# Two-layer encoder: windowed grouped-query attention, spatial gating and convolutional gated feed-forward

A Trainium2 kernel in Tile, and a series of changes to it. Each change is traced through the code, then its result is given.

The kernel keeps the residual stream in `xr` and runs `DEPTH` 2 layers over 256 rows, with transposed activations held in 43 slots of tag `sl`. Weights arrive on the SP queue into three `raw` slots. ScalarE and VectorE split them into high and low F32R parts, and TensorE accumulates three partial products per block in PSUM. Each row's inverse RMS is applied after its matmul, through `r1`, `ra`, `rs` and the tables from `as_rows`; `attend` is a generator whose five steps are interleaved with the weight chunks. Some small transposes are queued in `waiting` and issued by `let_in` in the middle of a later matmul block. Order between engines comes from the tracked reads and writes of each tile, and the slot counts bound how far loads run ahead.

## The reference

~~~python
import jax, jax.numpy as jnp
from jax import lax
import numpy as np
D_MODEL = 2048
BATCH = 1
SEQ = 256
DEPTH = 2
HEAD_DIM = 128
ATTN_WIDTH = D_MODEL // 2
N_Q_HEADS = ATTN_WIDTH // HEAD_DIM
N_KV_HEADS = max(1, N_Q_HEADS // 4)
GQA_GROUP = N_Q_HEADS // N_KV_HEADS
KV_WIDTH = N_KV_HEADS * HEAD_DIM
WINDOW = 128
BLOCK = 128
GMLP_WIDTH = D_MODEL - ATTN_WIDTH
GMLP_HEAD_DIM = 128
N_GMLP_HEADS = GMLP_WIDTH // GMLP_HEAD_DIM
CHUNK = 128
IN_WIDTH = ATTN_WIDTH + 2 * KV_WIDTH + 2 * GMLP_WIDTH
D_FF = 5632
CONV_WIDTH = 3
ROPE_THETA = 10000.0
EPS = 1e-6
MASK_VALUE = -1e30
kernel_name = "hybrid_window_gqa_sgu_convffn_encoder"
def rms_norm(x, g):
    xf = x.astype(jnp.float32)
    y = xf * lax.rsqrt(jnp.mean(xf * xf, axis=-1, keepdims=True) + EPS)
    return (y * g.astype(jnp.float32)).astype(x.dtype)
def layer_norm(x, g, b):
    xf = x.astype(jnp.float32)
    mu = jnp.mean(xf, axis=-1, keepdims=True)
    xc = xf - mu
    y = xc * lax.rsqrt(jnp.mean(xc * xc, axis=-1, keepdims=True) + EPS)
    return (y * g.astype(jnp.float32) + b.astype(jnp.float32)).astype(x.dtype)
def rope_tables(seq):
    inv_freq = ROPE_THETA ** (-jnp.arange(0, HEAD_DIM, 2, dtype=jnp.float32) / HEAD_DIM)
    ang = jnp.arange(seq, dtype=jnp.float32)[:, None] * inv_freq[None, :]
    return jnp.cos(ang), jnp.sin(ang)
def apply_rope(x, cos, sin):
    xf = x.astype(jnp.float32)
    x1, x2 = jnp.split(xf, 2, axis=-1)
    c = cos[None, :, None, :]
    s = sin[None, :, None, :]
    return jnp.concatenate([x1 * c - x2 * s, x2 * c + x1 * s], axis=-1).astype(x.dtype)
def banded_window_attention(q, k, v, sink):
    B, S, _, D = q.shape
    nb = S // BLOCK
    qb = q.reshape(B, nb, BLOCK, N_KV_HEADS, GQA_GROUP, D)
    def band(t):
        tp = jnp.pad(t, ((0, 0), (BLOCK, BLOCK), (0, 0), (0, 0)))
        tp = tp.reshape(B, nb + 2, BLOCK, N_KV_HEADS, D)
        return jnp.concatenate([tp[:, :-2], tp[:, 1:-1], tp[:, 2:]], axis=2)
    kb, vb = band(k), band(v)
    s = jnp.einsum('bnqhgd,bnkhd->bnhgqk', qb, kb).astype(jnp.float32) * (D ** -0.5)
    blk = jnp.arange(nb)[:, None, None]
    q_pos = blk * BLOCK + jnp.arange(BLOCK)[None, :, None]
    k_pos = blk * BLOCK - BLOCK + jnp.arange(3 * BLOCK)[None, None, :]
    valid = (jnp.abs(k_pos - q_pos) <= WINDOW) & (k_pos >= 0) & (k_pos < S)
    s = jnp.where(valid[None, :, None, None], s, MASK_VALUE)
    sk = sink.astype(jnp.float32).reshape(N_KV_HEADS, GQA_GROUP)[None, None, :, :, None, None]
    m = jnp.maximum(jnp.max(s, axis=-1, keepdims=True), sk)
    p = jnp.exp(s - m)
    probs = p / (jnp.sum(p, axis=-1, keepdims=True) + jnp.exp(sk - m))
    out = jnp.einsum('bnhgqk,bnkhd->bnqhgd', probs.astype(v.dtype), vb)
    return out.reshape(B, S, N_Q_HEADS * D)
def chunked_spatial_gating(u, v, ln_g, ln_b, w_s, b_s):
    B, S, _ = u.shape
    nc = S // CHUNK
    vn = layer_norm(v, ln_g, ln_b).reshape(B, nc, CHUNK, N_GMLP_HEADS, GMLP_HEAD_DIM)
    f = jnp.einsum('hpq,bcqhd->bcphd', w_s, vn) + b_s.T[None, None, :, :, None]
    return u * f.reshape(B, S, GMLP_WIDTH)
def depthwise_conv_centred(h, w, b):
    S = h.shape[1]
    half = CONV_WIDTH // 2
    hp = jnp.pad(h, ((0, 0), (half, half), (0, 0)))
    out = b
    for t in range(CONV_WIDTH):
        out = out + hp[:, t:t + S] * w[t]
    return out
def conv_gated_ffn(h, w_up, conv_w, conv_b, w_down):
    a = depthwise_conv_centred(h @ w_up, conv_w, conv_b)
    g, u = jnp.split(a, 2, axis=-1)
    return (jax.nn.silu(g) * u) @ w_down
def setup_inputs(seed: int = 0) -> dict:
    key = jax.random.key(seed)
    ks = jax.random.split(key, 20)
    f32 = jnp.float32
    nrm = lambda k, shape, scale: jax.random.normal(k, shape, f32) * scale
    res_scale = (2.0 * DEPTH) ** -0.5
    return {
        "x": jax.random.normal(ks[0], (BATCH, SEQ, D_MODEL), f32),
        "norm1_g": 1.0 + nrm(ks[1], (DEPTH, D_MODEL), 0.02),
        "w_in": nrm(ks[2], (DEPTH, D_MODEL, IN_WIDTH), D_MODEL ** -0.5),
        "q_norm_g": 1.0 + nrm(ks[3], (DEPTH, HEAD_DIM), 0.02),
        "k_norm_g": 1.0 + nrm(ks[4], (DEPTH, HEAD_DIM), 0.02),
        "sink": nrm(ks[5], (DEPTH, N_Q_HEADS), 0.5),
        "sgu_ln_g": 1.0 + nrm(ks[6], (DEPTH, GMLP_WIDTH), 0.02),
        "sgu_ln_b": nrm(ks[7], (DEPTH, GMLP_WIDTH), 0.02),
        "w_s": nrm(ks[8], (DEPTH, N_GMLP_HEADS, CHUNK, CHUNK), 0.5 * CHUNK ** -0.5),
        "b_s": 1.0 + nrm(ks[9], (DEPTH, N_GMLP_HEADS, CHUNK), 0.02),
        "attn_out_g": 1.0 + nrm(ks[10], (DEPTH, ATTN_WIDTH), 0.02),
        "sgu_out_g": 1.0 + nrm(ks[11], (DEPTH, GMLP_WIDTH), 0.02),
        "w_o": nrm(ks[12], (DEPTH, D_MODEL, D_MODEL), D_MODEL ** -0.5 * res_scale),
        "norm2_g": 1.0 + nrm(ks[13], (DEPTH, D_MODEL), 0.02),
        "w_up": nrm(ks[14], (DEPTH, D_MODEL, 2 * D_FF), D_MODEL ** -0.5),
        "conv_w": nrm(ks[15], (DEPTH, CONV_WIDTH, 2 * D_FF), CONV_WIDTH ** -0.5),
        "conv_b": nrm(ks[16], (DEPTH, 2 * D_FF), 0.01),
        "w_down": nrm(ks[17], (DEPTH, D_FF, D_MODEL), D_FF ** -0.5 * res_scale),
    }
def reference(x, norm1_g, w_in, q_norm_g, k_norm_g, sink, sgu_ln_g, sgu_ln_b, w_s, b_s,
              attn_out_g, sgu_out_g, w_o, norm2_g, w_up, conv_w, conv_b, w_down):
    B, S, _ = x.shape
    cos, sin = rope_tables(S)
    splits = [ATTN_WIDTH, ATTN_WIDTH + KV_WIDTH, ATTN_WIDTH + 2 * KV_WIDTH,
              ATTN_WIDTH + 2 * KV_WIDTH + GMLP_WIDTH]
    for l in range(DEPTH):
        h = rms_norm(x, norm1_g[l])
        q, k, v, gu, gv = jnp.split(h @ w_in[l], splits, axis=-1)
        q = apply_rope(rms_norm(q.reshape(B, S, N_Q_HEADS, HEAD_DIM), q_norm_g[l]), cos, sin)
        k = apply_rope(rms_norm(k.reshape(B, S, N_KV_HEADS, HEAD_DIM), k_norm_g[l]), cos, sin)
        v = v.reshape(B, S, N_KV_HEADS, HEAD_DIM)
        attn = banded_window_attention(q, k, v, sink[l])
        sgu = chunked_spatial_gating(jax.nn.gelu(gu), jax.nn.gelu(gv),
                                     sgu_ln_g[l], sgu_ln_b[l], w_s[l], b_s[l])
        mixed = jnp.concatenate([rms_norm(attn, attn_out_g[l]), rms_norm(sgu, sgu_out_g[l])], axis=-1)
        x = x + mixed @ w_o[l]
        x = x + conv_gated_ffn(rms_norm(x, norm2_g[l]), w_up[l], conv_w[l], conv_b[l], w_down[l])
    return x
_drawn_inputs = setup_inputs
def setup_inputs(seed=0):
    import zlib
    import numpy as np
    out = dict(_drawn_inputs(seed))
    spreads = {}
    factors = {'norm1_g': 3.239,
     'q_norm_g': 8.0,
     'k_norm_g': 8.0,
     'sink': 8.0,
     'sgu_ln_g': 8.0,
     'sgu_ln_b': 8.0,
     'b_s': 7.399,
     'attn_out_g': 6.052,
     'sgu_out_g': 6.297,
     'norm2_g': 5.563,
     'conv_b': 8.0}
    for name, (base, spread) in spreads.items():
        noise = np.random.default_rng([zlib.crc32(name.encode()), seed]).standard_normal(out[name].shape)
        drawn = base * np.exp(spread * noise) if base else spread * noise
        out[name] = __import__('jax').numpy.asarray(drawn.astype(out[name].dtype))
    for name, factor in factors.items():
        out[name] = (out[name] * factor).astype(out[name].dtype)
    return out
~~~

## The kernel

This version passes the check below.

~~~python
from contextlib import ExitStack
import concourse.bass as bass
import concourse.tile as tile
from concourse import mybir
from concourse.masks import make_identity
from concourse._compat import with_exitstack
F32 = mybir.dt.float32
F32R = mybir.dt.float32r
AF = mybir.ActivationFunctionType
ALU = mybir.AluOpType
AX = mybir.AxisListType
P = 128
D = 2048
SEQ = 256
DEPTH = 2
DFF = 5632
HD = 128
NQ = 8
EPS = 1e-6
MASKED = -1e30
NK = D // P
NF = DFF // P
W = 512
KB = 4
UW = 256
UB = 8
AHEAD = 100000
WARM = 9
C_N1, C_AG, C_SG, C_N2, C_CW = 0, 16, 24, 32, 48
N_COL = 48 + 4 * 2 * NF
R_QG, R_KG, R_SINK, R_LG, R_LB, R_BS = 0, 128, 256, 264, 264 + 1024, 264 + 2048
@with_exitstack
def encoder(ctx: ExitStack, tc: tile.TileContext, xT, x, w_in, w_gu, w_o, w_up, w_down, wsT, pcol, prow, rope, out):
    nc = tc.nc
    pool = lambda name, bufs, **kw: ctx.enter_context(tc.tile_pool(name=name, bufs=bufs, **kw))
    const = pool("const", 1)
    lay = pool("lay", 2)
    slots = pool("slots", 43)
    rowp = pool("rowp", 4)
    evp = pool("evp", 4)
    rawp = pool("rawp", 3)
    hip = pool("hip", 4)
    lop = pool("lop", 4)
    scr = pool("scr", 4)
    small = pool("small", 2)
    mmp = pool("mmp", 3, space=bass.MemoryType.PSUM)
    tpp = pool("tpp", 2, space=bass.MemoryType.PSUM)
    def sl(shape, dt=F32):
        return slots.tile(shape, dt, tag="sl", name="sl")
    def row(tag):
        return rowp.tile([P, W], F32, tag=tag, name=tag)
    def ev():
        return evp.tile([P, 2, SEQ], F32, tag="ev", name="ev")
    def sc(shape):
        return scr.tile(shape, F32, tag="sc", name="sc")
    def st(shape, tag):
        return small.tile(shape, F32, tag=tag, name=tag)
    def mm():
        return mmp.tile([P, 2, W], F32, tag="mm", name="mm")
    def tp(shape):
        return tpp.tile(shape, F32, tag="tp", name="tp")
    xr = const.tile([P, 2, D], F32, tag="xr", name="xr")
    def urgent():
        return tc.high_priority(offset=AHEAD)
    def load_first(dst, src):
        tc.keep_in_program_order(nc.sync.dma_start(dst, src))
    with urgent():
        pc = lay.tile([P, N_COL], F32, tag="pc", name="pc")
        nc.scalar.dma_start(pc[:, :C_CW], pcol[0, :, :C_CW])
    ones = const.tile([P, P], F32, tag="ones", name="ones")
    with urgent():
        nc.vector.memset(ones, 1.0)
        warm = tp([P, P])
        for _ in range(WARM):
            nc.tensor.matmul(warm, ones, ones, start=True, stop=True)
        xs = [sl([P, 2, SEQ]) for _ in range(2)]
        first_raws = [rawp.tile([P, 4 * W], F32, tag="raw", name="raw") for _ in range(2)]
        for k in range(KB):
            load_first(xs[k // 2][:, k % 2, :], xT[:, k, :])
            load_first(first_raws[0][:, k * W : (k + 1) * W], w_in[0, 2, :, k * W : (k + 1) * W])
        for k in range(KB):
            load_first(first_raws[1][:, k * W : (k + 1) * W], w_in[0, 0, :, k * W : (k + 1) * W])
    mhalf = const.tile([P, 8], F32, tag="mhalf", name="mhalf")
    nc.scalar.activation(mhalf, ones[:, :8], AF.Copy, scale=-0.5)
    def lo_part(lo, part, hi):
        nc.vector.tensor_tensor(out=lo, in0=part, in1=hi.bitcast(F32), op=ALU.subtract)
    def split_weights(src, loaded=None, later=None):
        n = src.shape[-1]
        with urgent():
            raw = loaded
            if raw is None:
                raw = rawp.tile([P, 4 * W], F32, tag="raw", name="raw")
                nc.sync.dma_start(raw[:, :n], src)
            step = 2 * W if loaded is None else W
            his, los = [], []
            for h in range(0, n, 2 * W):
                hi = hip.tile([P, 2 * W], F32R, tag="hi", name="hi")
                lo = lop.tile([P, 2 * W], F32R, tag="lo", name="lo") if later is None else None
                for a in range(0, 2 * W, step):
                    part = raw[:, h + a : h + a + step]
                    cs = slice(a, a + step)
                    nc.scalar.activation(hi[:, cs], part, AF.Copy)
                    if later is None:
                        lo_part(lo[:, cs], part, hi[:, cs])
                    else:
                        later.append((part, hi[:, cs]))
                his.append(hi)
                los.append(lo)
        return his, los
    def split_later(later):
        los = []
        with urgent():
            for part, hi in later:
                lo = lop.tile([P, 2 * W], F32R, tag="lo", name="lo")
                lo_part(lo, part, hi)
                los.append(lo)
        return los
    def latest(engine=mybir.EngineType.PE):
        return next(i for i in reversed(nc.cur_bb.bb.instructions) if i.engine == engine)
    waiting = []
    def let_in():
        while waiting:
            with tc.issue_after(latest()), urgent():
                waiting.pop(0)()
    def rows_by_cols(ps, acts, src, first, last, raw=None, apart=False):
        his, los = split_weights(src, raw)
        def product(m, kk, part):
            cs = slice(kk % 2 * W, (kk % 2 + 1) * W)
            w = (his if part < 2 else los)[kk // 2][:, cs]
            nc.tensor.matmul(
                ps[m], acts[kk][:, part % 2, m * P : (m + 1) * P], w,
                start=first and kk == 0 and part == 0, stop=last and kk == KB - 1 and part == 2,
            )
        if apart:
            for m in range(2):
                for kk in range(KB):
                    for part in range(3):
                        product(m, kk, part)
            return
        for kk in range(KB):
            for m in range(2):
                product(m, kk, 0)
                product(m, kk, 1)
            for m in range(2):
                product(m, kk, 2)
            if kk == 1:
                let_in()
    def unit(acts, w):
        ps = mm()
        his, los = [], []
        for b in range(0, NK, UB):
            h, lo = split_weights(w[:, b * UW : (b + UB) * UW])
            his += h
            los += lo
        def tile_of(tiles, k, i):
            c = k % KB * UW + i * P
            return tiles[k // KB][:, c : c + P]
        for k in range(NK):
            for i in range(2):
                x1 = acts[k].rearrange("p a b -> p (a b)")
                nc.tensor.matmul(ps[:, i, :], tile_of(his, k, i), x1, start=k == 0, stop=False)
            if k == 5:
                let_in()
        for i in range(2):
            for k in range(NK):
                nc.tensor.matmul(
                    ps[:, i, :SEQ], tile_of(los, k, i), acts[k][:, 0, :], start=False, stop=k == NK - 1
                )
        return ps
    def pair(acts, ws):
        pss, his, los, later = [mm(), mm()], [], [], []
        for n, w in enumerate(ws):
            hs = []
            for b in range(0, len(acts), UB):
                h, lo = split_weights(w[:, b * UW : (b + UB) * UW], later=later if n else None)
                hs += h
                los += lo if n == 0 else []
            for k in range(len(acts)):
                for i in range(2):
                    c = k % KB * UW + i * P
                    x1 = acts[k].rearrange("p a b -> p (a b)")
                    nc.tensor.matmul(pss[n][:, i, :], hs[k // KB][:, c : c + P], x1, start=k == 0, stop=False)
        for n in range(2):
            los = split_later(later) if n else los
            for k in range(len(acts)):
                for i in range(2):
                    c = k % KB * UW + i * P
                    nc.tensor.matmul(
                        pss[n][:, i, :SEQ], los[k // KB][:, c : c + P], acts[k][:, 0, :], start=False, stop=k == len(acts) - 1
                    )
        return pss
    def joined(ps):
        with urgent():
            rest = ev()
            nc.scalar.copy(rest, ps[:, :, SEQ:])
            s = ev()
            nc.vector.tensor_tensor(out=s, in0=ps[:, :, :SEQ], in1=rest, op=ALU.add)
        return s
    def split_act(src, g):
        t = sl([P, 2, SEQ], F32R)
        nc.scalar.activation(t[:, 0, :], src, AF.Copy, scale=g)
        nc.vector.scalar_tensor_tensor(
            out=t[:, 1, :], in0=src, scalar=g, in1=t[:, 0, :].bitcast(F32), op0=ALU.mult, op1=ALU.subtract
        )
        return t
    def split_plain(src):
        t = sl([P, 2, SEQ], F32R)
        nc.scalar.activation(t[:, 0, :], src, AF.Copy)
        nc.vector.tensor_tensor(out=t[:, 1, :], in0=src, in1=t[:, 0, :].bitcast(F32), op=ALU.subtract)
        return t
    def parts(src, shape):
        hi, lo = sl(shape, F32R), sl(shape, F32R)
        nc.scalar.activation(hi, src, AF.Copy)
        nc.vector.tensor_tensor(out=lo, in0=src, in1=hi.bitcast(F32), op=ALU.subtract)
        return hi, lo
    def matmul3(out, a, b, start=True, stop=True):
        nc.tensor.matmul(out, a[0], b[0], start=start, stop=False)
        nc.tensor.matmul(out, a[0], b[1], start=False, stop=False)
        nc.tensor.matmul(out, a[1], b[0], start=False, stop=stop)
    def add_squares(acc, src, first):
        if first:
            nc.scalar.activation(acc, src, AF.Square)
        else:
            junk = sc([P, 2, SEQ])
            nc.scalar.activation(junk, src, AF.Square)
            nc.vector.tensor_tensor(out=acc, in0=acc, in1=junk, op=ALU.add)
    def inv_rms(sums, n, tag, width, r=None):
        v = st([P, width], tag + "v")
        nc.vector.tensor_scalar(v, sums, 1.0 / n, EPS, op0=ALU.mult, op1=ALU.add)
        r = st([P, width], tag + "r") if r is None else r
        nc.gpsimd.tensor_tensor(out=r, in0=v, in1=mhalf[:, :width], op=ALU.pow)
        return r
    def inv_rms_cols(acc, n, tag):
        nc.vector.tensor_tensor(out=acc[:, 0, :], in0=acc[:, 0, :], in1=acc[:, 1, :], op=ALU.add)
        got = st([P, 2], tag + "r")
        def turned():
            t = tp([P, 2, P])
            for m in range(2):
                nc.tensor.transpose(t[:, m, :], acc[:, 0, m * P : (m + 1) * P], ident)
            v = st([P, 2], tag + "s")
            nc.vector.tensor_reduce(out=v, in_=t, axis=AX.X, op=ALU.add)
            inv_rms(v, n, tag, 2, got)
        waiting.append(turned)
        return got
    def sum_squares(ssq, c):
        for m in range(2):
            junk = sc([P, W])
            nc.scalar.activation(junk, xr[:, m, c * W : (c + 1) * W], AF.Square, accum_out=ssq[:, m, c : c + 1])
    def inv_rms_rows(ssq, tag):
        v = st([P, 2], tag + "s")
        nc.vector.tensor_reduce(out=v, in_=ssq, axis=AX.X, op=ALU.add)
        return inv_rms(v, D, tag, 2)
    def as_rows(r):
        rb = lay.tile([P, SEQ], F32, tag="rb", name="rb")
        def turned():
            t = tp([P, SEQ])
            for m in range(2):
                nc.tensor.transpose(t[:, m * P : (m + 1) * P], r[:, m : m + 1].to_broadcast([P, P]), ident)
            nc.scalar.copy(rb, t)
        waiting.append(turned)
        return rb
    def layer_params(l, eng):
        pc = lay.tile([P, N_COL], F32, tag="pc", name="pc")
        eng.dma_start(pc[:, :C_CW], pcol[l, :, :C_CW])
        return pc
    def layer_params_rest(l, pc, eng):
        qk = lay.tile([P, 264], F32, tag="qk", name="qk")
        eng.dma_start(qk, prow[l : l + 1, 0:264].partition_broadcast(P))
        eng.dma_start(pc[:, C_CW:], pcol[l, :, C_CW:])
        return qk
    def rope_tables(qk, ropes):
        tabs = []
        for g0 in (R_QG, R_KG):
            t = sl([P, 2, 2, HD])
            for m in range(2):
                nc.vector.tensor_tensor(out=t[:, 0, m, :], in0=ropes[:, 0, m, :], in1=qk[:, g0 : g0 + HD], op=ALU.mult)
                for a, b in ((0, 64), (64, 0)):
                    nc.vector.tensor_tensor(
                        out=t[:, 1, m, a : a + 64],
                        in0=ropes[:, 1, m, a : a + 64],
                        in1=qk[:, g0 + b : g0 + b + 64],
                        op=ALU.mult,
                    )
            tabs.append(t)
        nsink = lay.tile([P, NQ], F32, tag="nsink", name="nsink")
        nc.vector.tensor_scalar_mul(nsink, qk[:, R_SINK : R_SINK + NQ], -1.0)
        return tabs, nsink
    def gating_tables(l):
        ws = [sl([P, 4, P]) for _ in range(2)]
        for i in range(2):
            nc.sync.dma_start(ws[i], wsT[l, :, 4 * i : 4 * i + 4, :])
        rows = []
        for r0 in (R_LG, R_LB, R_BS):
            for i in range(2):
                t = sl([P, W])
                nc.sync.dma_start(t, prow[l : l + 1, r0 + i * W : r0 + (i + 1) * W].partition_broadcast(P))
                rows.append(t)
        return ws, rows
    def rotate(rows, m, nh, tab):
        v = rows.rearrange("p (h d) -> p h d", d=HD)
        a = sl([P, nh, HD])
        nc.vector.tensor_tensor(
            out=a, in0=v, in1=tab[:, 0, m, :].unsqueeze(1).to_broadcast([P, nh, HD]), op=ALU.mult
        )
        b = sl([P, nh, HD])
        for lo, hi in ((0, 64), (64, 0)):
            nc.vector.tensor_tensor(
                out=b[:, :, lo : lo + 64],
                in0=v[:, :, hi : hi + 64],
                in1=tab[:, 1, m, lo : lo + 64].unsqueeze(1).to_broadcast([P, nh, 64]),
                op=ALU.mult,
            )
        nc.vector.tensor_tensor(out=a, in0=a, in1=b, op=ALU.add)
        return a
    def head_squares(rows, nh, ms):
        sq = sc([P, nh * HD])
        nc.scalar.activation(sq, rows, AF.Square)
        nc.vector.tensor_reduce(out=ms, in_=sq.rearrange("p (h d) -> p h d", d=HD), axis=AX.X, op=ALU.add)
    def gained(tiles, g0, pc):
        return [split_act(t[:, i, :], pc[:, g0 + 2 * j + i : g0 + 2 * j + i + 1]) for j, t in enumerate(tiles) for i in range(2)]
    def attend(g, ps, r, kT, v, tab, qk, nsink, acc, pc, outs):
        ms = st([P, 2, 4], "qms")
        rot = []
        for m in range(2):
            q = row("q")
            with urgent():
                nc.scalar.activation(q, ps[:, m, :], AF.Copy, scale=r[:, m : m + 1])
            head_squares(q, 4, ms[:, m, :])
            rot.append(rotate(q, m, 4, tab))
        qr = inv_rms(ms.rearrange("p a b -> p (a b)"), HD, "q", 8)
        qs = st([P, 8], "qs")
        nc.vector.tensor_scalar_mul(qs, qr, HD**-0.5)
        yield
        qT = []
        for h in range(0, 4, 2):
            t = tp([P, 2, SEQ])
            for i in range(2):
                for m in range(2):
                    nc.tensor.transpose(t[:, i, m * P : (m + 1) * P], rot[m][:, h + i, :], ident)
            pq = parts(t, [P, 2, SEQ])
            qT += [[v[:, i, :] for v in pq] for i in range(2)]
        yield
        nmx = st([P, 4, 2], "nmx")
        scores = []
        for h in range(4):
            t = tp([P, 2, SEQ])
            s = sl([P, 2, SEQ])
            for m in range(2):
                matmul3(t[:, m, :], [v[:, m * P : (m + 1) * P] for v in qT[h]], [v[:, g, :] for v in kT])
            for m in range(2):
                nc.vector.scalar_tensor_tensor(
                    out=s[:, m, :],
                    in0=t[:, m, :],
                    scalar=qs[:, 4 * m + h : 4 * m + h + 1],
                    in1=mask[:, m, :],
                    op0=ALU.mult,
                    op1=ALU.add,
                )
            nc.vector.tensor_reduce(out=nmx[:, h, :], in_=s, axis=AX.X, op=ALU.max, negate=True)
            scores.append(s)
        sink = qk[:, R_SINK + 4 * g : R_SINK + 4 * g + 4].unsqueeze(2).to_broadcast([P, 4, 2])
        nsk = nsink[:, 4 * g : 4 * g + 4].unsqueeze(2).to_broadcast([P, 4, 2])
        nm = st([P, 4, 2], "nm")
        nc.vector.tensor_tensor(out=nm, in0=nmx, in1=nsk, op=ALU.min)
        es = st([P, 4, 2], "es")
        nc.vector.tensor_tensor(out=es, in0=nm, in1=sink, op=ALU.add)
        rs = st([P, 4, 2], "rs")
        for h in range(4):
            for m in range(2):
                nc.scalar.activation(
                    scores[h][:, m, :], scores[h][:, m, :], AF.Exp, bias=nm[:, h, m : m + 1], accum_out=rs[:, h, m : m + 1]
                )
        nc.scalar.activation(es, es, AF.Exp)
        nc.vector.tensor_tensor(out=rs, in0=rs, in1=es, op=ALU.add)
        rec = st([P, 4, 2], "rec")
        nc.vector.reciprocal(rec, rs)
        for pr in range(2):
            yield
            for i in range(2):
                h = 2 * pr + i
                for m in range(2):
                    nc.vector.tensor_scalar_mul(scores[h][:, m, :], scores[h][:, m, :], rec[:, h, m : m + 1])
            pT = []
            for b in range(2):
                t = tp([P, 2, SEQ])
                for i in range(2):
                    for m in range(2):
                        nc.tensor.transpose(
                            t[:, i, m * P : (m + 1) * P], scores[2 * pr + i][:, m, b * P : (b + 1) * P], ident
                        )
                pT.append(parts(t.rearrange("p a b -> p (a b)"), [P, W]))
            t = tp([P, W])
            for b in range(2):
                matmul3(t, [w[:, g * HD : (g + 1) * HD] for w in v[b]], pT[b], b == 0, b == 1)
            o = sl([P, 2, SEQ])
            nc.scalar.copy(o.rearrange("p a b -> p (a b)"), t)
            add_squares(acc, o, g == 0 and pr == 0)
            outs.extend(gained([o], C_AG + 4 * g + 2 * pr, pc))
        yield
    qk = None
    ident = const.tile([P, P], F32, tag="ident", name="ident")
    make_identity(nc, ident)
    mask = const.tile([P, 2, SEQ], F32, tag="mask", name="mask")
    nc.gpsimd.memset(mask, 0.0)
    nc.gpsimd.affine_select(
        out=mask[:, 0, P:], in_=mask[:, 0, P:], compare_op=ALU.is_ge, fill=MASKED,
        base=0, pattern=[[-1, P]], channel_multiplier=1,
    )
    nc.gpsimd.affine_select(
        out=mask[:, 1, :P], in_=mask[:, 1, :P], compare_op=ALU.is_ge, fill=MASKED,
        base=0, pattern=[[1, P]], channel_multiplier=-1,
    )
    params = (pc, qk)
    hT = []
    def next_rows(c, gain, pcs):
        def turned():
            for j in (2 * c, 2 * c + 1):
                t = tp([P, 2, SEQ])
                for i in range(2):
                    for m in range(2):
                        nc.tensor.transpose(
                            t[:, i, m * P : (m + 1) * P], xr[:, m, (2 * j + i) * P : (2 * j + i + 1) * P], ident
                        )
                for i in range(2):
                    g = gain + 2 * j + i
                    hT.append(split_act(t[:, i, :], pcs[:, g : g + 1]))
        waiting.append(turned)
    def first_rows(b):
        with urgent():
            for j in (2 * b, 2 * b + 1):
                if b:
                    t = sl([P, 2, SEQ])
                    nc.sync.dma_start(t, xT[:, 2 * j : 2 * j + 2, :])
                else:
                    t = xs[j]
                for i in range(2):
                    c = C_N1 + 2 * j + i
                    hT.append(split_act(t[:, i, :], pc[:, c : c + 1]))
    def residual(ps, c, r=None):
        with urgent():
            for m in range(2):
                to = xr[:, m, c * W : (c + 1) * W]
                if r is None:
                    nc.vector.tensor_tensor(out=to, in0=ps[m], in1=to, op=ALU.add)
                else:
                    nc.vector.scalar_tensor_tensor(
                        out=to, in0=ps[m], scalar=r[:, m : m + 1], in1=to, op0=ALU.mult, op1=ALU.add
                    )
    ssq = st([P, 2, 4], "ssq")
    NB = NK // KB
    for l in range(DEPTH):
        pc, qk = params
        acts = hT
        def in_rows(ps, c, b):
            src = w_in[l, c, :, b * KB * W : (b + 1) * KB * W]
            raw = first_raws.pop(0) if l == 0 and first_raws else None
            rows_by_cols(ps, acts[b * KB : b * KB + KB], src, b == 0, b == NB - 1, raw)
        psk, psq = mm(), mm()
        for b in range(NB):
            if l == 0:
                first_rows(b)
                with tc.issue_after(latest(mybir.EngineType.Activation)):
                    if b == 1:
                        ropes = const.tile([P, 2, 2, HD], F32, tag="ropes", name="ropes")
                        nc.scalar.dma_start(ropes, rope)
                        qk = layer_params_rest(0, pc, nc.scalar)
                    if b == 2:
                        for m in range(2):
                            nc.scalar.dma_start(xr[:, m, :], x[:, m, :])
            if b == NB - 1:
                if l == 0:
                    for c in range(4):
                        sum_squares(ssq, c)
                tabs, nsink = rope_tables(qk, ropes)
                r1 = inv_rms_rows(ssq, "x")
            in_rows([psk[:, m, :] for m in range(2)], 2, b)
            if l == 0:
                in_rows([psq[:, m, :] for m in range(2)], 0, b)
        r1b = as_rows(r1)
        if l:
            for b in range(NB):
                in_rows([psq[:, m, :] for m in range(2)], 0, b)
        acca = sl([P, 2, SEQ])
        atts = []
        kms = st([P, 2, 2], "kms")
        kv = []
        for m in range(2):
            t = sl([P, W])
            with urgent():
                nc.scalar.activation(t, psk[:, m, :], AF.Copy, scale=r1[:, m : m + 1])
            head_squares(t[:, : 2 * HD], 2, kms[:, m, :])
            kv.append(t)
        rk = inv_rms(kms.rearrange("p a b -> p (a b)"), HD, "k", 4)
        krot = []
        for m in range(2):
            a = rotate(kv[m][:, : 2 * HD], m, 2, tabs[1])
            nc.vector.tensor_tensor(
                out=a, in0=a, in1=rk[:, 2 * m : 2 * m + 2].unsqueeze(2).to_broadcast([P, 2, HD]), op=ALU.mult
            )
            krot.append(a)
        vs = [parts(kv[m][:, 2 * HD :], [P, 2 * HD]) for m in range(2)]
        kT = []
        def turned_keys():
            t = tp([P, 2, SEQ])
            for h in range(2):
                for m in range(2):
                    nc.tensor.transpose(t[:, h, m * P : (m + 1) * P], krot[m][:, h, :], ident)
            kT.extend(parts(t, [P, 2, SEQ]))
        def chunk(c, steps):
            t = mm()
            ps = [t[:, m, :] for m in range(2)]
            for b in range(NB):
                in_rows(ps, c, b)
                for step in steps[b]:
                    step()
            return t
        def group_steps(g, ps):
            it = attend(g, ps, r1, kT, vs, tabs[0], qk, nsink, acca, pc, atts)
            return lambda: next(it)
        first = group_steps(0, psq)
        first()
        ps = chunk(1, [[turned_keys], [first], [], [first]] if l else [[], [], [turned_keys], [first]])
        second = group_steps(1, ps)
        second()
        ws, lrows = gating_tables(l)
        vn = []
        stats = st([P, 2, 2, 6], "bns")
        for i in range(2):
            between = [[[first], [first, second], [first], [second]], [[], [second], [], [second]]]
            if l:
                between[0] = [[first], [second], [first], [second]]
            ps = chunk(3 + i, between[i])
            for m in range(2):
                t = row("vn")
                with urgent():
                    nc.scalar.activation(t, ps[:, m, :], AF.Copy, scale=r1[:, m : m + 1])
                nc.scalar.activation(t, t, AF.Gelu_apprx_tanh)
                nc.vector.bn_stats(out=stats[:, m, i, :], in_=t)
                vn.append(t)
        mv = st([P, 2, 2], "mv")
        for m in range(2):
            nc.vector.bn_aggr(out=mv[:, m, :], in_=stats[:, m, :, :])
        var = st([P, 2], "lnv")
        nc.vector.tensor_scalar_add(var, mv[:, :, 1], EPS)
        rstd = st([P, 2], "lnr")
        nc.gpsimd.tensor_tensor(out=rstd, in0=var, in1=mhalf[:, :2], op=ALU.pow)
        r1b2 = r1b.unsqueeze(1).to_broadcast([P, 2, SEQ])
        sg, fs = [], []
        def gated(u):
            s = joined(unit(acts, w_gu[l, u]))
            with urgent():
                nc.vector.tensor_tensor(out=s, in0=s, in1=r1b2, op=ALU.mult)
                t = sl([P, 2, SEQ])
                nc.scalar.activation(t, s, AF.Gelu_apprx_tanh)
            sg.append(t)
        def spatial(u):
            i, a = u // 2, 2 * (u % 2)
            f = tp([P, 2, SEQ])
            for h in range(2):
                for m in range(2):
                    nc.tensor.matmul(
                        f[:, h, m * P : (m + 1) * P],
                        vn[2 * i + m][:, (a + h) * P : (a + h + 1) * P],
                        ws[i][:, a + h, :],
                        start=True,
                        stop=True,
                    )
            s = sl([P, 2, SEQ])
            bs = lrows[4 + i].rearrange("p (h q) -> p h q", q=P)
            for m in range(2):
                ms = slice(m * P, (m + 1) * P)
                nc.vector.tensor_tensor(out=s[:, :, ms], in0=f[:, :, ms], in1=bs[:, a : a + 2, :], op=ALU.add)
            fs.append(s)
        accs = sl([P, 2, SEQ])
        for i in range(2):
            for m in range(2):
                t = vn[2 * i + m]
                nc.vector.tensor_scalar(t, t, mv[:, m, 0:1], rstd[:, m : m + 1], op0=ALU.subtract, op1=ALU.mult)
                nc.vector.tensor_tensor(out=t, in0=t, in1=lrows[i], op=ALU.mult)
                nc.vector.tensor_tensor(out=t, in0=t, in1=lrows[2 + i], op=ALU.add)
        def gate(u):
            with urgent():
                nc.vector.tensor_tensor(out=sg[u], in0=sg[u], in1=fs[u], op=ALU.mult)
                add_squares(accs, sg[u], u == 0)
        gated(0)
        ra = inv_rms_cols(acca, D // 2, "a")
        gated(1)
        for u in range(2):
            spatial(u)
            gate(u)
        gated(2)
        for u in range(2, 4):
            spatial(u)
        gate(2)
        gated(3)
        gate(3)
        with urgent():
            gates = gained(sg, C_SG, pc)
        hT = []
        ssq = st([P, 2, 4], "ssq")
        def out_rows(half, c, r):
            t = mm()
            ps = [t[:, m, :] for m in range(2)]
            for b in range(2):
                src = w_o[l, c, :, (half * 2 + b) * KB * W : (half * 2 + b + 1) * KB * W]
                rows_by_cols(ps, (atts, gates)[half][b * KB : b * KB + KB], src, b == 0, b == 1)
            residual(ps, c, r)
        for c in range(4):
            if c == 2:
                rs = inv_rms_cols(accs, D // 2, "s")
            out_rows(0, c, ra)
        for c in range(4):
            out_rows(1, c, rs)
            next_rows(c, C_N2, pc)
            sum_squares(ssq, c)
        acts2 = hT
        r2b2 = []
        more = l + 1 < DEPTH
        if more:
            pc1 = layer_params(l + 1, nc.sync)
            params = (pc1, layer_params_rest(l + 1, pc1, nc.sync))
        def convolved(ps, ch):
            s = joined(ps)
            nc.vector.tensor_tensor(out=s, in0=s, in1=r2b2[0], op=ALU.mult)
            t = sc([P, 2, SEQ])
            for i in range(2):
                col = lambda j: pc[:, C_CW + j * 2 * NF + ch + i : C_CW + j * 2 * NF + ch + i + 1]
                nc.scalar.activation(t[:, i, :], s[:, i, :], AF.Identity, bias=col(3), scale=col(1))
                nc.vector.scalar_tensor_tensor(
                    out=t[:, i, 1:], in0=s[:, i, : SEQ - 1], scalar=col(0), in1=t[:, i, 1:], op0=ALU.mult, op1=ALU.add
                )
                nc.vector.scalar_tensor_tensor(
                    out=t[:, i, : SEQ - 1], in0=s[:, i, 1:], scalar=col(2), in1=t[:, i, : SEQ - 1], op0=ALU.mult, op1=ALU.add
                )
            return t
        for f0, f1 in ((0, 24), (24, NF)):
            ys = []
            for f in range(f0, f1, 2):
                y = sl([P, 2, SEQ])
                if f == 0:
                    ps = unit(acts2, w_up[l, f // 2])
                    r2b2.append(as_rows(inv_rms_rows(ssq, "y")).unsqueeze(1).to_broadcast([P, 2, SEQ]))
                    ps2 = unit(acts2, w_up[l, NF // 2])
                else:
                    ps, ps2 = pair(acts2, [w_up[l, f // 2], w_up[l, (NF + f) // 2]])
                nc.scalar.activation(y, convolved(ps, f), AF.Silu)
                t = convolved(ps2, NF + f)
                nc.vector.tensor_tensor(out=y, in0=y, in1=t, op=ALU.mult)
                for i in range(2):
                    ys.append(split_plain(y[:, i, :]))
            last = f1 == NF
            if last and more:
                hT = []
                ssq = st([P, 2, 4], "ssq")
            for c in range(4):
                end = last and not more and c == 3
                ps = [tp([P, W]) for _ in range(2)] if end else (lambda t: [t[:, m, :] for m in range(2)])(mm())
                for k in range(f0, f1, KB):
                    src = w_down[l, c, :, k * W : (k + KB) * W]
                    rows_by_cols(ps, ys[k - f0 : k - f0 + KB], src, k == f0, k + KB == f1, None, end and k + KB == f1)
                if not (last and not more):
                    residual(ps, c)
                    if last:
                        next_rows(c, C_N1, params[0])
                        sum_squares(ssq, c)
                    continue
                for m in range(2):
                    step = W // 2 if end and m else W
                    for a in range(0, W, step):
                        to = xr[:, m, c * W + a : c * W + a + step]
                        with urgent():
                            nc.vector.tensor_tensor(out=to, in0=ps[m][:, a : a + step], in1=to, op=ALU.add)
                        (nc.scalar if end and a else nc.sync).dma_start(out[:, m, c * W + a : c * W + a + step], to)
def kernel(x, norm1_g, w_in, q_norm_g, k_norm_g, sink, sgu_ln_g, sgu_ln_b, w_s, b_s,
           attn_out_g, sgu_out_g, w_o, norm2_g, w_up, conv_w, conv_b, w_down):
    import numpy as np
    import concourse.bacc as bacc
    from concourse.bass_utils import run_bass_kernel_spmd
    a = lambda v: np.asarray(v)
    L = DEPTH
    def blocks(w, n):
        w = w.reshape(L, -1, P, w.shape[2] // n, n).transpose(0, 3, 2, 1, 4)
        return np.ascontiguousarray(w.reshape(L, w.shape[1], P, -1))
    def cols(v):
        return a(v).reshape(L, -1, P).transpose(0, 2, 1)
    wi = a(w_in)
    NG = 3 * W
    xf = a(x).reshape(SEQ, D)
    arrays = {
        "xT": np.ascontiguousarray(xf.T.reshape(NK, P, SEQ).transpose(1, 0, 2)),
        "x": np.ascontiguousarray(xf.reshape(2, P, D).transpose(1, 0, 2)),
        "w_in": blocks(np.concatenate([wi[:, :, :NG], wi[:, :, NG + D // 2 :]], axis=2), W),
        "w_gu": blocks(wi[:, :, NG : NG + D // 2], UW),
        "w_o": blocks(a(w_o), W),
        "w_up": blocks(a(w_up), UW),
        "w_down": blocks(a(w_down), W),
        "wsT": np.ascontiguousarray(a(w_s).transpose(0, 3, 1, 2)),
        "pcol": np.ascontiguousarray(
            np.concatenate(
                [cols(norm1_g), cols(attn_out_g), cols(sgu_out_g), cols(norm2_g), cols(conv_w), cols(conv_b)], axis=2
            )
        ),
        "prow": np.ascontiguousarray(
            np.concatenate(
                [a(q_norm_g), a(k_norm_g), a(sink), a(sgu_ln_g), a(sgu_ln_b), a(b_s).reshape(L, -1)], axis=1
            )
        ),
    }
    freq = (10000.0 ** (-np.arange(0, HD, 2, dtype=np.float64) / HD)).astype(np.float32)
    ang = (np.arange(SEQ, dtype=np.float32)[:, None] * freq[None, :]).astype(np.float64)
    cos, sin = np.cos(ang).astype(np.float32), np.sin(ang).astype(np.float32)
    rope = np.stack([np.concatenate([cos, cos], 1), np.concatenate([-sin, sin], 1)])
    arrays["rope"] = np.ascontiguousarray(rope.reshape(2, 2, P, HD).transpose(2, 0, 1, 3))
    nc = bacc.Bacc("TRN2", target_bir_lowering=False, num_devices=1)
    args = [
        nc.dram_tensor(f"in_{n}", v.shape, mybir.dt.from_np(v.dtype), kind="ExternalInput").ap() for n, v in arrays.items()
    ]
    out = nc.dram_tensor("out_x", (P, 2, D), F32, kind="ExternalOutput").ap()
    with tile.TileContext(nc) as tc:
        encoder(tc, *args, out)
    r = run_bass_kernel_spmd(nc, [{f"in_{n}": v for n, v in arrays.items()}], core_ids=[0])
    return np.ascontiguousarray(np.asarray(r.results[0]["out_x"]).transpose(1, 0, 2)).reshape(x.shape)
~~~

## The check

Each version is built for the chip and then run in the instruction-level simulator with its race detector on. The run must end, and the outputs must be finite and agree with the reference within bounds. A version can fail by a data race (a PSUM bank conflict among them), a semaphore race, a deadlock, NaN or inf, wrong values, a read of memory that it has not written, or a refusal by the build. The simulator fills memory that was never written with NaN and refuses most reads of bytes that still belong to an earlier tile. Tile gives a tile its slot at its first write; tiles of one tag take their slots in the order in which the code first writes them, while other ready work may be reordered; a deadlock over slots is found when the kernel is built.

## Change 1, to the kernel above

~~~diff
--- before.py
+++ after.py
@@ -464,11 +464,11 @@
                         ropes = const.tile([P, 2, 2, HD], F32, tag="ropes", name="ropes")
                         nc.scalar.dma_start(ropes, rope)
                         qk = layer_params_rest(0, pc, nc.scalar)
-                    if b == 2:
-                        for m in range(2):
-                            nc.scalar.dma_start(xr[:, m, :], x[:, m, :])
             if b == NB - 1:
                 if l == 0:
+                    with tc.issue_after(latest(mybir.EngineType.SP)), urgent():
+                        for m in range(2):
+                            nc.sync.dma_start(xr[:, m, :], x[:, m, :])
                     for c in range(4):
                         sum_squares(ssq, c)
                 tabs, nsink = rope_tables(qk, ropes)
~~~

The load of `x` into `xr` moves from the Activation queue at `b == 2` to the SP queue at `b == NB - 1`, issued urgently behind the latest SP instruction. Two things are to be checked: whether both halves of `xr` are written before `sum_squares` and `residual` read them, and whether the `tc.issue_after` edge and the SP queue's slot waits admit an order without a cycle.

The new loop runs `nc.sync.dma_start(xr[:, m, :], x[:, m, :])` for `m` 0 and 1, so each half of 2048 columns is written whole. The next lines call `sum_squares(ssq, c)` for four `c`, each reading 512 columns of both halves; `residual` is first called in the `w_o` loops. Every reader is traced after the loads and waits for their full semaphore count, which the page "DMA: Bandwidth & Descriptors" of the Trainium skill equates with landed data. The first place holds.

At `b == 3` the latest SP instruction is the `xT` load for `j` 7 in `first_rows(3)`. Up to it tag `sl` has taken 2 `xs`, 6 `t` and 14 `hT` tiles, 22 of 43, so that load waits for no slot. `xr` has one buffer in `const` and no earlier access, so its loads await no release. Weight loads on the same queue wait for `raw` slots, which are freed by splits whose matmuls read `hT` and weights, never `xr`. No path leads back to the moved loads.

Verdict: it passes the check.

Result: the version passed the check.

## Change 2, on top of change 1

~~~diff
--- before.py
+++ after.py
@@ -25,7 +25,7 @@
 UW = 256
 UB = 8
 AHEAD = 100000
-WARM = 9
+WARM = 10
 C_N1, C_AG, C_SG, C_N2, C_CW = 0, 16, 24, 32, 48
 N_COL = 48 + 4 * 2 * NF
 R_QG, R_KG, R_SINK, R_LG, R_LB, R_BS = 0, 128, 256, 264, 264 + 1024, 264 + 2048
@@ -348,15 +348,16 @@
             for m in range(2):
                 matmul3(t[:, m, :], [v[:, m * P : (m + 1) * P] for v in qT[h]], [v[:, g, :] for v in kT])
             for m in range(2):
-                nc.vector.scalar_tensor_tensor(
+                nc.vector.tensor_tensor_reduce(
                     out=s[:, m, :],
                     in0=t[:, m, :],
-                    scalar=qs[:, 4 * m + h : 4 * m + h + 1],
                     in1=mask[:, m, :],
-                    op0=ALU.mult,
-                    op1=ALU.add,
+                    scale=qs[:, 4 * m + h : 4 * m + h + 1],
+                    scalar=-3e38,
+                    op0=ALU.add,
+                    op1=ALU.max,
+                    accum_out=nmx[:, h, m : m + 1],
                 )
-            nc.vector.tensor_reduce(out=nmx[:, h, :], in_=s, axis=AX.X, op=ALU.max, negate=True)
             scores.append(s)
         sink = qk[:, R_SINK + 4 * g : R_SINK + 4 * g + 4].unsqueeze(2).to_broadcast([P, 4, 2])
         nsk = nsink[:, 4 * g : 4 * g + 4].unsqueeze(2).to_broadcast([P, 4, 2])
@@ -583,7 +584,6 @@
                 nc.vector.tensor_tensor(out=sg[u], in0=sg[u], in1=fs[u], op=ALU.mult)
                 add_squares(accs, sg[u], u == 0)
         gated(0)
-        ra = inv_rms_cols(acca, D // 2, "a")
         gated(1)
         for u in range(2):
             spatial(u)
@@ -605,6 +605,7 @@
                 src = w_o[l, c, :, (half * 2 + b) * KB * W : (half * 2 + b + 1) * KB * W]
                 rows_by_cols(ps, (atts, gates)[half][b * KB : b * KB + KB], src, b == 0, b == 1)
             residual(ps, c, r)
+        ra = inv_rms_cols(acca, D // 2, "a")
         for c in range(4):
             if c == 2:
                 rs = inv_rms_cols(accs, D // 2, "s")
~~~

Scores and row maxima now come from one `tensor_tensor_reduce` writing `s` and `nmx`, the `ra` call moves from after `gated(0)` to just before the `w_o` loops, and `WARM` becomes 10. Two things are to be checked: whether `nmx` holds the negated row maximum when `nm` takes its minimum with `nsk`, and whether `ra` is written by its queued `turned` before `residual` reads it.

The new instruction has `op1=ALU.max` and `accum_out=nmx[:, h, m : m + 1]`, and the `tensor_reduce` with `negate=True` is gone. `nmx` therefore holds the row maximum with its own sign. The line for `nm` still takes `min(nmx, nsk)`, with `nsk` equal to minus the sink. Wherever the maximum exceeds minus the sink, `nm` is minus the sink and the maximum is not subtracted.

`q_norm_g` and `k_norm_g` are scaled by 8, so a score is 64 times a dot product of two unit-RMS vectors of 128, times `HD**-0.5`: a standard deviation near 64. The sinks have one of 4. fp32 `Exp` overflows above about 88.7, some 1.4 deviations, so many unmasked keys cross it. The first `attend` writes infinities into `scores[h][:, m, :]`.

The second place holds: `acca` is folded once, and `turned` enters at `kk == 1` of `out_rows(0, 0, ra)`, before its `residual`. The extra warm-up matmul only rewrites `warm`, which nothing reads.

Verdict: it produces NaN or inf.

Result: the version produced NaN or inf.

~~~text
NonfiniteError: dt.float32@sl_841_set:[[512, 128], [1, 256]]_acted has 1883 nonfinite elements, 5.7464599609375%
~~~

## Change 3, to the kernel above

~~~diff
--- before.py
+++ after.py
@@ -348,20 +348,21 @@
             for m in range(2):
                 matmul3(t[:, m, :], [v[:, m * P : (m + 1) * P] for v in qT[h]], [v[:, g, :] for v in kT])
             for m in range(2):
-                nc.vector.scalar_tensor_tensor(
+                nc.vector.tensor_tensor_reduce(
                     out=s[:, m, :],
                     in0=t[:, m, :],
-                    scalar=qs[:, 4 * m + h : 4 * m + h + 1],
                     in1=mask[:, m, :],
-                    op0=ALU.mult,
-                    op1=ALU.add,
+                    scale=qs[:, 4 * m + h : 4 * m + h + 1],
+                    scalar=-3e38,
+                    op0=ALU.add,
+                    op1=ALU.max,
+                    accum_out=nmx[:, h, m : m + 1],
                 )
-            nc.vector.tensor_reduce(out=nmx[:, h, :], in_=s, axis=AX.X, op=ALU.max, negate=True)
             scores.append(s)
         sink = qk[:, R_SINK + 4 * g : R_SINK + 4 * g + 4].unsqueeze(2).to_broadcast([P, 4, 2])
         nsk = nsink[:, 4 * g : 4 * g + 4].unsqueeze(2).to_broadcast([P, 4, 2])
         nm = st([P, 4, 2], "nm")
-        nc.vector.tensor_tensor(out=nm, in0=nmx, in1=nsk, op=ALU.min)
+        nc.vector.scalar_tensor_tensor(out=nm, in0=nmx, scalar=-1.0, in1=nsk, op0=ALU.mult, op1=ALU.min)
         es = st([P, 4, 2], "es")
         nc.vector.tensor_tensor(out=es, in0=nm, in1=sink, op=ALU.add)
         rs = st([P, 4, 2], "rs")
~~~

One `tensor_tensor_reduce` now writes `s` and the row maxima in `nmx`, and a `scalar_tensor_tensor` with scalar -1.0 forms `nm`. Two things are to be checked: whether applying `scale` together with `mask` leaves `s` equivalent to the masked, scaled scores after the exponential, and whether `nm` is the negative of the larger of row maximum and sink.

`mask` is 0 or -1e30, and `qs` is positive, being `HD**-0.5` over the RMS of q. If `scale` multiplies `t` before the addition, `s` is what it was. If it multiplies the sum, unmasked entries are still `qs` times `t`, and masked ones become `qs` times -1e30. q has an RMS near 3.2, so `qs` is near 0.027 and the masked value near -2.7e28; `EPS` keeps `qs` below 89, so it stays finite. Either way `Exp` gives zero there. Only `t` lies in PSUM, within the limit of one PSUM tensor input that the page "PSUM — Partial Sum Buffer" of the Trainium skill sets for VectorE.

The loops over `h` 0 to 3 and `m` 0 to 1 write all eight columns of `nmx`, each once. The seed -3e38 lies below every masked value, and each row has 128 or more unmasked keys, so `nmx` is the true maximum, unnegated. Multiplying by -1.0 and taking the minimum with `nsk` gives min(-max, -sink), which is -max(max, sink). `nm` is the bias that the softmax needs.

Verdict: it passes the check.

Result: the version passed the check.

## Change 4, to the kernel above

~~~diff
--- before.py
+++ after.py
@@ -361,7 +361,7 @@
         sink = qk[:, R_SINK + 4 * g : R_SINK + 4 * g + 4].unsqueeze(2).to_broadcast([P, 4, 2])
         nsk = nsink[:, 4 * g : 4 * g + 4].unsqueeze(2).to_broadcast([P, 4, 2])
         nm = st([P, 4, 2], "nm")
-        nc.vector.tensor_tensor(out=nm, in0=nmx, in1=nsk, op=ALU.min)
+        nc.vector.scalar_tensor_tensor(out=nm, in0=nmx, scalar=-1.0, in1=nsk, op0=ALU.mult, op1=ALU.min)
         es = st([P, 4, 2], "es")
         nc.vector.tensor_tensor(out=es, in0=nm, in1=sink, op=ALU.add)
         rs = st([P, 4, 2], "rs")
@@ -605,6 +605,7 @@
                 src = w_o[l, c, :, (half * 2 + b) * KB * W : (half * 2 + b + 1) * KB * W]
                 rows_by_cols(ps, (atts, gates)[half][b * KB : b * KB + KB], src, b == 0, b == 1)
             residual(ps, c, r)
+        ra = inv_rms_cols(acca, D // 2, "a")
         for c in range(4):
             if c == 2:
                 rs = inv_rms_cols(accs, D // 2, "s")
~~~

The computation of `nm` now multiplies `nmx` by -1.0 before the minimum with `nsk`, and a second `inv_rms_cols(acca, D // 2, "a")` call is added before the `w_o` loops. Two things are to be checked: whether `nm` is the negative of the larger of row maximum and sink, and whether the `ra` that `residual` reads derives from each half of `acca` counted once.

`nc.vector.tensor_reduce(out=nmx[:, h, :], in_=s, axis=AX.X, op=ALU.max, negate=True)` stands unchanged, so `nmx` already holds minus the row maximum. The new line multiplies it by -1.0, which restores the positive maximum, and takes the minimum with `nsk`, minus the sink. For a maximum above minus the sink, `nm` is minus the sink.

With `q_norm_g` and `k_norm_g` scaled by 8, scores have a standard deviation near 64, and the sinks one of 4. `Exp` receives the score minus the sink, and fp32 overflows above about 88.7. Many unmasked keys exceed that, so `scores[h][:, m, :]` receives infinities in the first `attend` of layer 0.

The second place is also broken. `inv_rms_cols` adds `acc[:, 1, :]` into `acc[:, 0, :]` in place, and two calls leave the first half plus twice the second. That fault is met later: both calls come after the `attend` steps, and `acca` is built from their outputs, which the infinities have already reached.

Verdict: it produces NaN or inf.

Result: the version produced NaN or inf.

~~~text
NonfiniteError: dt.float32@sl_840_set:[[512, 128], [1, 256]]_acted has 1883 nonfinite elements, 5.7464599609375%
~~~

## Change 5, on top of change 1

~~~diff
--- before.py
+++ after.py
@@ -605,6 +605,7 @@
                 src = w_o[l, c, :, (half * 2 + b) * KB * W : (half * 2 + b + 1) * KB * W]
                 rows_by_cols(ps, (atts, gates)[half][b * KB : b * KB + KB], src, b == 0, b == 1)
             residual(ps, c, r)
+        ra = inv_rms_cols(acca, D // 2, "a")
         for c in range(4):
             if c == 2:
                 rs = inv_rms_cols(accs, D // 2, "s")
~~~

A second `ra = inv_rms_cols(acca, D // 2, "a")` is added before the `w_o` loops, while the call after `gated(0)` stays. Two things are to be checked: whether the `ra` passed to `out_rows` derives from a sum that counts each half of `acca` once, and whether its queued `turned` writes it before `residual` reads it.

`inv_rms_cols` begins with an in-place addition: `acc[:, 0, :]` becomes `acc[:, 0, :]` plus `acc[:, 1, :]`. Let S0 and S1 be the two halves, the squares of the even and the odd heads. The call after `gated(0)` leaves S0 + S1 in `acca[:, 0, :]`. Its `turned` enters at `k == 5` of the `unit` in `gated(1)` and reads that sum. The added call runs the same addition again, leaving S0 + 2·S1, and rebinds `ra`. Its own `turned` transposes this larger sum, and `inv_rms` raises it over 1024 to the power -0.5.

The second place holds. That `turned` enters at `kk == 1` of the first block in `out_rows(0, 0, ra)` and writes `got`; `residual(ps, c, r)` is traced after both blocks, so it reads a finished `ra`.

The value it reads is wrong. With equal halves the factor is the square root of 2/3, about 0.82 of the right one. `residual` multiplies every attention contribution by it, so both layers add attention about 18 percent too small.

Verdict: it gives wrong values.

Result: the version gave wrong values.

~~~text
output 0 (1, 256, 2048): relative error 2.215e-01 (under 2e-2 is asked for); farthest at (0, 177, 831): -4.755315780639648 for -22.189620971679688
~~~

## Change 6, to the kernel above

~~~diff
--- before.py
+++ after.py
@@ -25,7 +25,7 @@
 UW = 256
 UB = 8
 AHEAD = 100000
-WARM = 9
+WARM = 10
 C_N1, C_AG, C_SG, C_N2, C_CW = 0, 16, 24, 32, 48
 N_COL = 48 + 4 * 2 * NF
 R_QG, R_KG, R_SINK, R_LG, R_LB, R_BS = 0, 128, 256, 264, 264 + 1024, 264 + 2048
@@ -583,7 +583,6 @@
                 nc.vector.tensor_tensor(out=sg[u], in0=sg[u], in1=fs[u], op=ALU.mult)
                 add_squares(accs, sg[u], u == 0)
         gated(0)
-        ra = inv_rms_cols(acca, D // 2, "a")
         gated(1)
         for u in range(2):
             spatial(u)
@@ -605,6 +604,7 @@
                 src = w_o[l, c, :, (half * 2 + b) * KB * W : (half * 2 + b + 1) * KB * W]
                 rows_by_cols(ps, (atts, gates)[half][b * KB : b * KB + KB], src, b == 0, b == 1)
             residual(ps, c, r)
+        ra = inv_rms_cols(acca, D // 2, "a")
         for c in range(4):
             if c == 2:
                 rs = inv_rms_cols(accs, D // 2, "s")
~~~

The `ra = inv_rms_cols(acca, D // 2, "a")` call moves from after `gated(0)` to just before the `w_o` loops, and `WARM` becomes 10. Two things are to be checked: whether the 43 slots of tag `sl` suffice with `acca` held until the later `turned`, and whether that `turned` is let in and writes `ra` before the first `residual` reads it.

During gating, tag `sl` holds at most 16 `acts`, 8 `atts`, 4 `sg`, 4 `fs`, 2 `ws`, 6 `lrows`, `acca` and `accs`: 42 of 43. The 8 `gates` are first written after `sg[3]`, whose value needs the matmuls of `gated(3)`, the last readers of `acts`. Those 16 slots are free by then, and the count is 34 with `acca` included. The late `turned` takes its `t` from PSUM and needs no `sl` slot, so the release of `acca` waits for none. The slots suffice.

When the `w_o` loops begin, `waiting` holds that one `turned`. `out_rows(0, 0, ra)` runs `rows_by_cols` for `b` 0, and at `kk == 1` `let_in` pops it. The transposes, the `tensor_reduce` and the `pow` that writes `got` are traced there. `residual(ps, c, r)` follows both blocks, so its read of `ra` is ordered after the write.

`acca` is folded by a single call, after all ten `attend` steps. The tenth warm-up matmul rewrites `warm`, which nothing reads.

Verdict: it passes the check.

Result: the version passed the check.

## Change 7, on top of change 6

~~~diff
--- before.py
+++ after.py
@@ -355,13 +355,13 @@
                     in1=mask[:, m, :],
                     op0=ALU.mult,
                     op1=ALU.add,
+                    accum_out=nmx[:, h, m : m + 1],
                 )
-            nc.vector.tensor_reduce(out=nmx[:, h, :], in_=s, axis=AX.X, op=ALU.max, negate=True)
             scores.append(s)
         sink = qk[:, R_SINK + 4 * g : R_SINK + 4 * g + 4].unsqueeze(2).to_broadcast([P, 4, 2])
         nsk = nsink[:, 4 * g : 4 * g + 4].unsqueeze(2).to_broadcast([P, 4, 2])
         nm = st([P, 4, 2], "nm")
-        nc.vector.tensor_tensor(out=nm, in0=nmx, in1=nsk, op=ALU.min)
+        nc.vector.scalar_tensor_tensor(out=nm, in0=nmx, scalar=-1.0, in1=nsk, op0=ALU.mult, op1=ALU.min)
         es = st([P, 4, 2], "es")
         nc.vector.tensor_tensor(out=es, in0=nm, in1=sink, op=ALU.add)
         rs = st([P, 4, 2], "rs")
@@ -583,6 +583,7 @@
                 nc.vector.tensor_tensor(out=sg[u], in0=sg[u], in1=fs[u], op=ALU.mult)
                 add_squares(accs, sg[u], u == 0)
         gated(0)
+        ra = inv_rms_cols(acca, D // 2, "a")
         gated(1)
         for u in range(2):
             spatial(u)
@@ -604,7 +605,6 @@
                 src = w_o[l, c, :, (half * 2 + b) * KB * W : (half * 2 + b + 1) * KB * W]
                 rows_by_cols(ps, (atts, gates)[half][b * KB : b * KB + KB], src, b == 0, b == 1)
             residual(ps, c, r)
-        ra = inv_rms_cols(acca, D // 2, "a")
         for c in range(4):
             if c == 2:
                 rs = inv_rms_cols(accs, D // 2, "s")
~~~

The score `scalar_tensor_tensor` gains `accum_out` into `nmx` in place of the negated `tensor_reduce`, `nm` negates `nmx` itself, and the `ra` call returns to after `gated(0)`. Two things are to be checked: whether `accum_out` with `op1=ALU.add` leaves each row's maximum in `nmx`, and whether every `attend` step has added its squares to `acca` before `inv_rms_cols` folds it.

The score instruction names `op0=ALU.mult` and `op1=ALU.add` and no maximum, and what its `accum_out` gathers along a row is a sum. In half 0 the mask keeps key 128 + j for j up to p, and in half 1 it keeps key j from p on. Every row except p = 127 of half 0 and p = 0 of half 1 thus contains at least one -1e30. For such a row `nmx` is near -1e30 times the count of masked keys. Multiplied by -1.0 it is hugely positive, and the minimum with `nsk` gives minus the sink.

The row maximum is then never subtracted. The gains of q and k are scaled by 8, so scores have a standard deviation near 64, and the sinks one of 4. fp32 `Exp` overflows above about 88.7, so `scores[h][:, m, :]` receives infinities in the first `attend`.

The second place holds. Each `attend` takes five steps, and the direct calls `first()` and `second()`, `chunk(1, ...)` and `between` run all ten before `gated(0)`, so `acca` is complete when it is folded.

Verdict: it produces NaN or inf.

Result: the version produced NaN or inf.

~~~text
NonfiniteError: dt.float32@sl_841_set:[[512, 128], [1, 256]]_acted has 1867 nonfinite elements, 5.6976318359375%
~~~
